# Transformer block with window pooling, rotary attention and product-key experts

A Trainium2 kernel in raw Bass, and a series of changes to it. Each change is traced through the code, then its result is given.

The kernel processes six 128-token tiles, four of a prompt and two of a sample, through a normalised input projection, window pooling, rotary attention, an output projection and a product-key expert layer. Matrix products in the projections and attention are computed by the tensor engine from high and low float32 parts, which ScalarE and VectorE produce by copying and subtracting. Each engine runs its own instruction stream, and every handover between engines is a counted semaphore written out by hand. SBUF is laid out at fixed word offsets, so several tensors share the same arena words at different phases, and the eight PSUM banks are reused in the same way. For attention, the keys and queries are transposed into PSUM bank pairs 6-7 and 4-5, split into high and low parts, and then multiplied per head half in `scores`.

## The inputs

The reference program's inputs, by name, type and shape:

~~~text
x_prompt: float32 [1, 512, 1024]
x_sample: float32 [1, 256, 1024]
norm1_g: float32 [1, 1024]
w_in: float32 [1, 1024, 1280]
pool_w: float32 [1, 4, 128, 128]
pool_scale: float32 [1, 512]
q_norm_g: float32 [1, 64]
k_norm_g: float32 [1, 64]
w_out: float32 [1, 1024, 1024]
norm2_g: float32 [1, 1024]
peer_wq: float32 [1, 1024, 2048]
peer_subkeys: float32 [1, 8, 2, 128, 128]
peer_u: float32 [1, 16384, 1024]
peer_v: float32 [1, 16384, 1024]
~~~

## The kernel

This version passes the check below. Parts that the changes do not touch are left out, as marked.

~~~python
import numpy as np
from contextlib import ExitStack
import concourse.bass as bass
from concourse import mybir
P = 128
D = 1024
KD = D // P
SEQ_TILES = ((0, 4), (4, 2))
TT = 6
TOK = TT * P
HALF = TOK // 2
WC = 256
N_WIN, N_WOUT, HEADS = 5, 4, 8
N_W = N_WIN + N_WOUT + HEADS
QK = 640
K_COL, V_COL, POOL_COL = 512, 640, 768
ZW = 1280
NK = 128
TOPK = 16
EPS = 1e-6
LOWEST = -3.4028234663852886e38
GRID_W, ROPE_HALF, ROPE_THETA = 64, 32, 10000.0
WINDOWS = (2, 4, 8, 16)
DT = 4
NDEN, NSPA = DT * P, (TT - DT) * P
BLK = 32
NBLK = NDEN // BLK
SG = 4
NG_DEN = NDEN // SG
CH = 8
RING = 6
DOTS = 2 * NK
SBUF0 = 16512
ITEMS = 2 * DOTS
PARTS = 8 * 15
def group_slab(g):
    return 8 + g * 105 // NG_DEN
def topk_slab(q):
    return q * 80 // PARTS
def dots_by(e):
    return min(5 * max(min(e - 6, 75), 0) // 3 + 11 * max(e - 81, 0) // 4, 243)
def items_by(e):
    return min(ITEMS, dots_by(NK - 1) + (ITEMS - dots_by(NK - 1)) * max(e - 1, 0) // 124)
def slab_at(i):
    return (NK - CH + i) % NK
GELU_LATE = min(e for e in range(NK) if items_by(e) >= DOTS) + 2
class Steps:
    def __init__(self, eng, sem):
        self.eng, self.sem, self.n = eng, sem, 0
    def did(self, instruction):
        instruction.then_inc(self.sem, 1)
        self.n += 1
        return self.n
    def settle(self):
        self.eng.wait_ge(self.sem, self.n)
    def step(self, instruction):
        self.did(instruction)
        self.settle()
    def rewind(self):
        self.settle()
        self.eng.sem_inc(self.sem, -self.n)
        self.n = 0
def build(nc, io):
    F32, F32R, U32 = mybir.dt.float32, mybir.dt.float32r, mybir.dt.uint32
    ALU, ACT, AX = mybir.AluOpType, mybir.ActivationFunctionType, mybir.AxisListType
    ds = bass.ds
    ctx = ExitStack()
    with ctx:
        def sb(name, words, dt=F32):
            return ctx.enter_context(nc.sbuf_tensor(name, [P, words], dt))
        def sem(name):
            return ctx.enter_context(nc.semaphore(name))
        def at(name, word, words, dt=F32):
            return nc.alloc_sbuf_tensor_at(name, [P, words], dt, offset=SBUF0 + 4 * word)
        FTh_ = at("feat_hi", 0, 6144, F32R)
        FTl_ = at("feat_lo", 6144, 6144, F32R)
        Wr_ = at("w_raw", 12288, 4096)
        Wh_ = at("w_hi", 16384, 4096, F32R)
        Wl_ = at("w_lo", 20480, 4096, F32R)
        A_ = at("arena_a", 24576, 17664)
        B_ = at("arena_b", 42240, 5760)
        KV_ = at("keys_values", 48000, 3840, F32R)
        vecs = at("vecs", 51840, 20)
        ident = at("ident", 51864, P)
        iota = at("iota", 51992, P)
        poolw = at("poolw", 52120, 4 * P)
        st = at("stats", 52632, 384)
        iu = at("index_u32", 53016, 192, U32)
        iu2 = at("topk_u32", 24576 + 9728, 512, U32)
        SP_ = at("sparse", 48000, 3840)
        eidx_ = at("expert_ids", 48000 + 2816, 256, U32)
        ring_a, ring_b, ring_c = at("ring_a", 4096, 2048), at("ring_b", 6144 + 4096, 2048), at("ring_c", 16384, 2048)
        ua_hi, ua_lo = at("ua_hi", 24576 + 13312, 1024, F32R), at("ua_lo", 24576 + 14336, 1024, F32R)
        vh_ = at("v_hi_slots", 24576 + 4096, 4096, F32R)
        vla_, vlb_ = at("v_lo_slots_a", 24576 + 8192, 2048, F32R), at("v_lo_slots_b", 24576 + 15360, 2048, F32R)
        Gb_ = at("gates_b", 0, 4096)
        yf_ = at("y_final", 6144, 4096)
        ps = ctx.enter_context(nc.psum_tensor("ps", [P, 8, 512], F32))
        def view(buf, at, *shape):
            n = int(np.prod(shape))
            v = buf[:, at:at + n]
            if len(shape) == 2:
                return v.rearrange("p (a b) -> p a b", a=shape[0])
            if len(shape) == 3:
                return v.rearrange("p (a b c) -> p a b c", a=shape[0], b=shape[1])
            if len(shape) == 4:
                return v.rearrange("p (a b c d) -> p a b c d", a=shape[0], b=shape[1], c=shape[2])
            return v
# ... lines 109 to 114 left out
        PTh, PTl = (view(w, 0, 2, 4, 2 * P) for w in (Wh_, Wl_))
        qpT = view(A_, 6144, 2, 2, TOK)
        xs = view(A_, 6144, TT, D)
        skT = view(A_, 15360, 16, P)
        xst = view(A_, 6144, KD, TOK)
        pooled = [B_[:, 0:TOK], B_[:, TOK:2 * TOK], B_[:, 0:TOK], A_[:, 1024:1024 + TOK]]
        zn = view(B_, 1536, 2, QK)
        rt = view(B_, 2816, 2, 320)
        rt_dve = view(A_, 0, 2, 320)
        gqk = B_[:, 3456:4096]
        band = view(B_, 4096, 2, 5, P)
        Pb = view(B_, 0, 4, 512)
        kTh, kTl = KV_[:, 0:TOK], KV_[:, TOK:2 * TOK]
        Vh, Vl = view(KV_, 2 * TOK, TT, 192), view(KV_, 2 * TOK + TT * 192, TT, 192)
        Vh2, Vl2 = (v.rearrange("p t (a b) -> p t a b", a=3)[:, :, 0:3:2, :] for v in (Vh, Vl))
        cos = view(B_, 5376, TT, 2, 16)
        sin = view(B_, 5568, TT, 2, 16)
        ss1, rs1, ss2, rs2, tmp6 = (st[:, 6 * i:6 * i + 6] for i in range(5))
        ss10, rs10, tmp10 = st[:, 32:92], st[:, 92:152], st[:, 152:212]
        nmax, rsum, rrec = st[:, 212:224], st[:, 224:236], st[:, 236:248]
        table_word, exp_word = st[:, 264:265], st[:, 265:266]
        ssum8, srec8 = st[:, 248:256], st[:, 256:264]
        def yt(t):
            return y[:, t, :] if t < DT else SP_[:, (t - DT) * D:(t - DT + 1) * D]
        FDh, FDl = view(FTh_, 0, KD, NDEN), view(FTl_, 0, KD, NDEN)
        FSh, FSl = view(FTh_, KD * NDEN, KD, NSPA), view(FTl_, KD * NDEN, KD, NSPA)
# ... lines 141 to 163 left out
        CV = view(B_, 2368, HEADS, TOPK)
        IDX = view(B_, 2496, 2, P)
        CE = view(B_, 2752, HEADS, TOPK)
# ... lines 167 to 213 left out
            sem(n) for n in ("s_read", "oh2_ok", "oh1_ok", "ohg_ok", "g_mm", "g_ev"))
        g_out = [sem(f"g_out{i}") for i in range(2)]
        ce_ok, ce_exp, gate_ok, gts_ok, par_tr, par_ev = (
            sem(n) for n in ("ce_ok", "ce_exp", "gate_ok", "gts_ok", "par_tr", "par_ev"))
        ids_ok = [sem(f"ids_ok{i}") for i in range(2)]
        row_in = [sem(f"row_in{i}") for i in range(RING)]
        item_ok, hid_gelu = sem("item_ok"), sem("hid_gelu")
        v_in = [sem(f"v_in{i}") for i in range(4)]
        gel_in = [sem(f"gel_in{i}") for i in range(4)]
        G_in = [sem(f"G_in{i}") for i in range(2)]
        a_mul, a_hi, a_lo, v_hi, v_lo, a_mm, acc_done, acc_ev, done = (
            sem(n) for n in ("a_mul", "a_hi", "a_lo", "v_hi", "v_lo", "a_mm", "acc_done", "acc_ev", "done"))
        dve_step, zero_v = sem("dve_step"), sem("zero_v")
        y_tiles = (4, 5, 0, 1, 2, 3)
        score_tiles = (4, 5, 0, 1, 2, 3)
        spilled = {1: 0, 2: 1, 3: 2, 5: 3}
        topk_tiles = (1, 2, 5, 3)
        softmax_tiles = (0, 4, 1, 2, 5, 3)
        softmax_step = {t: topk_slab(30 * i + 29) + 1 for i, t in enumerate(topk_tiles)}
        softmax_step[0] = softmax_step[4] = -1
        flip_slab = {t: softmax_step[t] + 3 if t else 5 for t in range(DT)}
        def groups_in(e):
            return [g for g in range(NG_DEN) if group_slab(g) == e]
        def parts_in(e):
            return [q for q in range(PARTS) if topk_slab(q) == e]
        def score_unit(q):
            return q // 15 * 4 + q % 15 // 3 if q % 15 < 12 and q % 15 % 3 == 0 else None
        x_tiles = [io["x_prompt"][0, P * t:P * t + P, :] for t in range(4)] + \
                  [io["x_sample"][0, P * t:P * t + P, :] for t in range(2)]
        out_tiles = [io["y_prompt"][0, P * t:P * t + P, :] for t in range(4)] + \
                    [io["y_sample"][0, P * t:P * t + P, :] for t in range(2)]
        smalls = [(ident[:, :], io["ident"]), (iota[:, :], io["iota"]),
                  (poolw[:, :], io["pool_w"]), (gqk, io["gqk"].partition_broadcast(P)),
                  (B_[:, 5376:5760], io["rope"])]
        s_dram, gel_dram, g_dram, y_dram = io["s_dram"], io["gel_dram"], io["g_dram"], io["y_dram"]
        groups = [(0, 0, 0), (1, 0, 0), (0, 0, 1), (0, 2, 0), (0, 2, 1), (1, 0, 1)]
        units = [(q, hh, t + i) for q, t, hh in groups for i in range(2)]
        last_group = [max(g for g, x in enumerate(groups) if x[0] == q) for q in range(2)]
        def rope_views(t, scratch):
            src = zn[:, t % 2, :].rearrange("p (g a i) -> p g a i", a=2, i=16)
            dst = qkr[:, t, :].rearrange("p (g a i) -> p g a i", a=2, i=16)
            c = cos[:, t, :, :].unsqueeze(1).to_broadcast([P, 10, 2, 16])
            s = sin[:, t, :, :].unsqueeze(1).to_broadcast([P, 10, 2, 16])
            ta, tb = (scratch[:, i, :].rearrange("p (h g i) -> p h g i", g=2, i=16) for i in range(2))
            lo, hi = (src[:, :, a, :].rearrange("p (h g) i -> p h g i", g=2) for a in range(2))
            dlo, dhi = (dst[:, :, a, :].rearrange("p (h g) i -> p h g i", g=2) for a in range(2))
            return ta, tb, ((lo, c, hi, s, ALU.subtract, dlo), (lo, s, hi, c, ALU.add, dhi))
        NG = len(units) // 2
        NU = len(units)
        def pe_split_product(out, lh, ll, rh, rl, first, last):
            nc.tensor.matmul(out, lh, rh, start=first, stop=False)
            nc.tensor.matmul(out, lh, rl, start=False, stop=False)
            return nc.tensor.matmul(out, ll, rh, start=False, stop=last)
        block = ctx.enter_context(nc.Block())
        @block.sync
        def _(sp):
            def load_xt(k):
                sp.dma_start(xst[:, k, :], io["xT"][:, k, :]).then_inc(xt_in[k], 16)
            def load_w(n, slot):
                sp.dma_start(Wr[:, slot, :, :], io["w_all"][ds(n, 1), :, :, :].squeeze(0)).then_inc(w_in[slot], 16)
# ... lines 274 to 285 left out
            for dst, src in smalls:
                sp.dma_start(dst, src).then_inc(small_in, 16)
            for gi in range(2):
                sp.dma_start(band[:, gi, :, :], io["band"][gi]).then_inc(band_in[gi], 16)
# ... lines 290 to 305 left out
            def load_u(e):
                sp.dma_start(ur[e % 3], io["uT"][e]).then_inc(u_in[e % 3], 16)
            sp.wait_ge(y_ev, 6 + 24)
            load_u(0)
            def load_scores(i):
                t, h = topk_tiles[i // 8], i % 8
                sp.dma_start(s_in[:, i % 2, :, :], s_dram[h, :, spilled[t], :].rearrange("p (a b) -> p a b", a=2)
                             ).then_inc(s_load[i % 2], 16)
# ... lines 314 to 334 left out
            def load_v(e):
                sp.dma_start(vr[:, e % 4, :], io["v"][slab_at(e)]).then_inc(v_in[e % 4], 16)
            def load_gel(e):
                sp.dma_start(gel2[:, e % 4, :], gel_dram[slab_at(e)]).then_inc(gel_in[e % 4], 16)
            def load_gates(c, piece):
                b0 = 4 * piece
                sp.dma_start(G2[c % 2][:, b0:b0 + 4, :, :],
                             g_dram[slab_at(CH * c) // CH, :, b0:b0 + 4, :].rearrange("p b (e t) -> p b e t", e=CH)
                             ).then_inc(G_in[c % 2], 16)
# ... lines 344 to 394 left out
            for half in range(2):
                cols = slice(512 * half, 512 * half + 512)
                sp.wait_ge(acc_ev, 2 * DT - 1 + half)
                sp.dma_start(out_tiles[DT - 1][:, cols], yf[:, DT - 1, cols]).then_inc(done, 16)
            sp.wait_ge(done, 16 * (TT + 1))
        @block.scalar
        def _(act):
            act.sem_inc(exp_ok, 3)
            act.sem_inc(z_ev, 6)
            def w_split_hi(n):
                act.wait_ge(w_in[n % 2], 16 * (n // 2 + 1))
                if 2 <= n < 2 + N_WIN:
                    act.wait_ge(z_mm, 6 * (n - 1))
                elif n >= 2:
                    act.wait_ge(y_mm, 6 * (n - 1 - N_WIN))
                nc.scalar.activation(Wh[:, n % 2, :, :], Wr[:, n % 2, :, :], ACT.Copy).then_inc(w_hi, 1)
            act.dma_start(vecs[:, :], io["vecs"]).then_inc(vec_in, 16)
            act.dma_start(xst[:, 0, :], io["xT"][:, 0, :]).then_inc(xt_in[0], 16)
            act.wait_ge(w_half, 16)
            nc.scalar.activation(Wh[:, 0, 0:4, :], Wr[:, 0, 0:4, :], ACT.Copy).then_inc(w_half_hi, 1)
            act.wait_ge(vec_in, 16)
            for k in range(KD):
                if k == 2:
                    act.wait_ge(w_in[0], 16)
                    nc.scalar.activation(Wh[:, 0, 4:8, :], Wr[:, 0, 4:8, :], ACT.Copy).then_inc(w_hi, 1)
                act.wait_ge(xt_in[k], 16)
                nc.scalar.activation(FTh[:, k, :], xst[:, k, :], ACT.Copy, scale=g1[:, k:k + 1]).then_inc(ft_hi, 1)
            w_split_hi(1)
            act.wait_ge(warm, 1)
            for t in range(3):
                act.wait_ge(x_in[t], 16)
                if t:
                    act.wait_ge(sq1, t)
                nc.scalar.activation(ps[:, 6:8, :], y[:, t, :].rearrange("p (a b) -> p a b", a=2), ACT.Square,
                                     accum_out=ss1[:, t:t + 1]).then_inc(sq1, 1)
            act.wait_ge(var1, 1)
            nc.scalar.activation(rs1, tmp6, ACT.Sqrt).then_inc(root1, 1)
            act.wait_ge(rstd1_ok, 1)
            def z_out(c):
                for t in range(TT):
                    if c == 3 and t == 1:
                        act.wait_ge(var10, 1)
                        nc.scalar.activation(rs10, tmp10, ACT.Sqrt).then_inc(root10, 1)
                    act.wait_ge(z_mm, 6 * c + t + 1)
                    nc.scalar.activation(z[:, t, c * WC:(c + 1) * WC], ps[:, t, 0:WC], ACT.Copy,
                                         scale=rs1[:, t:t + 1]).then_inc(z_ev, 1)
            for c in range(N_WIN):
# ... lines 442 to 444 left out
            def pooled_out(gi):
                for q, (t0, n) in enumerate(SEQ_TILES):
                    act.wait_ge(pool_mm, 2 * gi + q + 1)
                    if gi >= 2:
                        act.wait_ge(mix_mm, 2 * (gi - 2) + q + 1)
                    nc.scalar.activation(pooled[gi][:, t0 * P:(t0 + n) * P], ps[:, q + (6 if gi == 3 else 0), 0:n * P],
                                         ACT.Copy).then_inc(pool_ev, 1)
            def mix_out(gi):
                for q, (t0, n) in enumerate(SEQ_TILES):
                    act.wait_ge(mix_mm, 2 * gi + q + 1)
                    nc.scalar.activation(FTh[:, 4 + gi, t0 * P:(t0 + n) * P], ps[:, q + (6 if gi == 3 else 2), 0:n * P],
                                         ACT.Copy, scale=pool_scale[:, gi:gi + 1]).then_inc(mix_hi, 1)
            def flip_out(r):
                act.wait_ge(qk_tr, r + 1)
                dst, b, ok = (kTh, 6, k_hi) if r == 0 else (FTh[:, r - 1, :], 6 - 2 * (r % 2), q_hi)
                nc.scalar.activation(dst[:, 0:512], ps[:, b, :], ACT.Copy).then_inc(ok, 1)
                nc.scalar.activation(dst[:, 512:768], ps[:, b + 1, 0:256], ACT.Copy).then_inc(ok, 1)
            nc.scalar.activation(exp_word, vecs[:, 0:1], ACT.Exp)
            act.wait_ge(zero_v, 2)
            nc.scalar.activation(Vh2, z[:, :, V_COL:V_COL + P].rearrange("p t (a b) -> p t a b", a=2),
                                 ACT.Copy).then_inc(v_parts, 1)
            pooled_out(0)
            flip_out(0)
            flip_out(1)
            pooled_out(1)
            mix_out(0)
            flip_out(2)
            pooled_out(2)
            mix_out(1)
# ... lines 474 to 476 left out
            def pt_out(j, u):
                n = SEQ_TILES[units[u][0]][1]
                if u % 2 == 0:
                    act.wait_ge(pv_mm, j * NG + (u // 2 + 1))
                act.wait_ge(p_tr, j * NU + (u + 5))
                nc.scalar.activation(PTh[:, u // 2 % 2, 0:n, (u % 2) * P:(u % 2 + 1) * P],
                                     ps[:, 3 + u % 3, 0:n * P].rearrange("p (a b) -> p a b", a=n),
                                     ACT.Copy).then_inc(pt_hi, 1)
            def o_out(j, q):
                t0, n = SEQ_TILES[q]
                act.wait_ge(pv_mm, j * NG + (last_group[q] + 3))
                nc.scalar.activation(FTh[:, ds(j, 1), t0 * P:(t0 + n) * P].squeeze(1), ps[:, 6 + q, 0:n * P],
                                     ACT.Copy).then_inc(o_hi, 1)
            def pair(j, first=False):
                for u, (q, hh, t) in enumerate(units):
# ... lines 492 to 516 left out
            def flipped(i):
                k = i % 8
                act.wait_ge(xn_tr, i + 1)
                nc.scalar.activation(FSh[:, k, :] if i < 8 else FDh[:, k, :],
                                     ps[:, 4 + i % 4, 0:NSPA if i < 8 else NDEN], ACT.Copy,
                                     scale=g2[:, k:k + 1]).then_inc(xn_hi, 1)
            for i, t in enumerate(y_tiles):
# ... lines 524 to 526 left out
                act.wait_ge(y_ev, 6 + 18 + i + 1)
                nc.scalar.activation(xs[:, t, :], yt(t), ACT.Square, accum_out=ss2[:, t:t + 1]).then_inc(sq2, 1)
            act.wait_ge(var2, 1)
            nc.scalar.activation(rs2, tmp6, ACT.Sqrt).then_inc(root2, 1)
# ... lines 531 to 533 left out
            for t in (0, 2):
                nc.scalar.activation(xs[:, t, :], yt(t), ACT.Copy, scale=rs2[:, t:t + 1]).then_inc(xs_act, 1)
            for i in range(8, 16):
                flipped(i)
            act.dma_start(y_dram.rearrange("t p d -> p t d"), y[:, 0:DT, :]).then_inc(y_out, 16)
            w_split_hi(10)
            def q_out(h, n):
                act.wait_ge(qp_mm, 4 * h + n + 1)
                dst = qpT[:, h % 2, n % 2, :]
                nc.scalar.activation(dst[:, NDEN:TOK] if n < 2 else dst[:, 0:NDEN],
                                     ps[:, n, 0:NSPA if n < 2 else NDEN], ACT.Copy).then_inc(qp_ev, 1)
            def score_out(h, i):
                t, b = score_tiles[i], 4 + (6 * h + i) % 4
# ... lines 547 to 552 left out
            def u_split_hi(e):
                act.wait_ge(u_in[e % 3], 16 * (e // 3 + 1))
                nc.scalar.activation(uh[e % 3], ur[e % 3], ACT.Copy).then_inc(u_hi, 1)
            for h in range(HEADS):
                if h >= 2:
# ... lines 558 to 572 left out
                if h + 11 < N_W:
                    act.wait_ge(w_in[(h + 11) % 2], 16 * ((h + 11) // 2 + 1))
                    act.wait_ge(qp_mm, 4 * h + 4)
                    nc.scalar.activation(Wh[:, (h + 11) % 2, :, :], Wr[:, (h + 11) % 2, :, :],
                                         ACT.Copy).then_inc(w_hi, 1)
                if h == 5:
                    u_split_hi(0)
# ... lines 580 to 595 left out
            def gates_out(g):
                b = g // 8
                act.wait_ge(g_mm, g + 1)
                if g % 8 == 0 and b >= 2:
                    act.wait_ge(g_out[b % 2], 64 * (b // 2))
                nc.scalar.activation(Gst[:, b % 2, :, (g % 8) * SG:(g % 8 + 1) * SG], G_ps[g % 2],
                                     ACT.Copy).then_inc(g_ev, 1)
            def exp_of(t):
                act.wait_ge(ce_ok, softmax_tiles.index(t) + 1)
                e = gts[:, t - DT, :, :] if t >= DT else CE
                nc.scalar.activation(e, e, ACT.Exp).then_inc(ce_exp, 1)
            def v_split_hi(e):
                act.wait_ge(v_in[e % 4], 16 * (e // 4 + 1))
                nc.scalar.activation(vh[:, e % 4, :], vr[:, e % 4, :], ACT.Copy).then_inc(v_hi, 1)
            def a_split_hi(e):
                act.wait_ge(a_mul, e + 1)
                nc.scalar.activation(Ah[:, e % 2, :], Aw[:, e % 2, :], ACT.Copy).then_inc(a_hi, 1)
            def store_g(b, piece):
                c0 = 4 * piece
                act.wait_ge(g_ev, 8 * b + 8)
                act.dma_start(g_dram[c0:c0 + 4, :, b, :].rearrange("c p x -> p c x"),
                              Gst[:, b % 2, CH * c0:CH * (c0 + 4), :].rearrange("p (c e) t -> p c (e t)", c=4)
                              ).then_inc(g_out[b % 2], 16)
# ... lines 619 to 650 left out
            def gelu_hid(chunk):
                act.wait_ge(item_ok, DOTS if chunk else 192)
                h_ = hid[:, 1, 64:P] if chunk else SP_[:, 2560:2752]
                nc.scalar.activation(h_, h_, ACT.Gelu).then_inc(hid_gelu, 1)
            for e in range(NK):
# ... lines 656 to 660 left out
                    v_split_hi(e + 3)
                if e + 7 < NK:
                    act.wait_ge(v_lo, e + 4)
                    act.dma_start(vr[:, (e + 7) % 4, :], io["v"][slab_at(e + 7)]).then_inc(v_in[(e + 7) % 4], 16)
                if e == 4:
                    gelu_hid(0)
                if e == GELU_LATE:
                    gelu_hid(1)
        @block.gpsimd
        def _(pool):
            for v in (Vh, Vl):
                nc.gpsimd.memset(v.bitcast(F32), 0.0).then_inc(zero_v, 1)
            steps = Steps(pool, rope_step)
            for t in range(0, TT, 2):
                pool.wait_ge(zn_ok, t // 2 + 1)
                ta, tb, turns = rope_views(t, rt)
                for a, c, b, s, op, dst in turns:
                    steps.did(nc.gpsimd.tensor_tensor(ta, a, c, ALU.mult))
                    steps.step(nc.gpsimd.tensor_tensor(tb, b, s, ALU.mult))
                    ins = nc.gpsimd.tensor_tensor(dst, ta, tb, op)
                    if op == ALU.subtract:
                        steps.step(ins)
                ins.then_inc(rope_ok, 1)
                pool.wait_ge(rope_ok, t // 2 + 1)
            def scale(j):
                for u, (q, hh, t) in enumerate(units):
                    n = SEQ_TILES[q][1]
                    pool.wait_ge(sum_inv, j * NU + (u + 1))
                    nc.gpsimd.tensor_tensor(Pb[:, u % 4, 0:n * P], Pb[:, u % 4, 0:n * P],
                                            rrec[:, u:u + 1].to_broadcast([P, n * P]), ALU.mult).then_inc(p_ok, 1)
            with pool.Fori(0, 4) as j:
                scale(j)
            pool.wait_ge(rstd2_ok, 1)
            pool.wait_ge(qp_mm, 4)
            pool.wait_ge(g2_in, 16)
            for s in range(2):
                nc.gpsimd.tensor_tensor(xg[:, s, :], yt(DT + s), g2r, ALU.mult).then_inc(xg_mul, 1)
                pool.wait_ge(xg_mul, s + 1)
                nc.gpsimd.tensor_tensor(xg[:, s, :], xg[:, s, :], rs2[:, DT + s:DT + s + 1].to_broadcast([P, D]),
                                        ALU.mult).then_inc(xg_ok, 1)
            v_rows = io["v"].rearrange("a b d -> (a b) d")
            def gather(n):
                m = n % DOTS
                if n < DOTS:
                    s, j = m // P, m % P
                    if j % 64 == 0:
                        pool.wait_ge(ids_ok[s], j // 64 + 1)
                else:
                    s, j = m % 2, m // 2
                if n >= RING:
                    pool.wait_ge(item_ok, n - RING + 1)
                nc.gpsimd.indirect_dma_start(
                    out=ring[n % RING], out_offset=None, in_=io["u_rows"] if n < DOTS else v_rows,
                    in_offset=bass.IndirectOffsetOnAxis(ap=eidx[:, s, j:j + 1], axis=0)).then_inc(row_in[n % RING], 16)
            pool.wait_ge(qp_mm, 4 * HEADS)
            before_v = dots_by(NK - 1)
            for n in range(before_v + 2):
                gather(n)
            sent = before_v + 2
            for e in range(NK):
                while sent < min(ITEMS, items_by(e) + 3):
                    gather(sent)
                    sent += 1
        @block.vector
        def _(dve):
# ... lines 726 to 730 left out
            def w_split_lo(n):
                dve.wait_ge(w_hi, n + 1)
                tt(Wl[:, n % 2, :, :], Wr[:, n % 2, :, :], Wh[:, n % 2, :, :].bitcast(F32),
                   ALU.subtract).then_inc(w_lo, 1)
            def newton(r, root, a, tmp, ok):
                dve.wait_ge(root, 1)
                steps.step(nc.vector.reciprocal(r, r))
                steps.step(tt(tmp[1], r, r, ALU.mult))
                steps.step(tt(tmp[1], tmp[1], a, ALU.mult))
                steps.step(ts(tmp[1], tmp[1], -0.5, 1.5, ALU.mult, ALU.add))
                return tt(r, r, tmp[1], ALU.mult)
            dve.wait_ge(w_half_hi, 1)
            tt(Wl[:, 0, 0:4, :], Wr[:, 0, 0:4, :], Wh[:, 0, 0:4, :].bitcast(F32), ALU.subtract).then_inc(w_half_lo, 1)
            for k in range(KD):
                if k == 2:
# ... lines 746 to 749 left out
                nc.vector.scalar_tensor_tensor(FTl[:, k, :], xst[:, k, :], g1[:, k:k + 1],
                                               FTh[:, k, :].bitcast(F32), ALU.mult, ALU.subtract).then_inc(ft_lo, 1)
            w_split_lo(1)
            for t in range(3, TT):
# ... lines 754 to 759 left out
            dve.wait_ge(sq1_dve, 3)
            ts(tmp6, ss1, 1.0 / D, EPS, ALU.mult, ALU.add).then_inc(var1, 1)
            newton(rs1, root1, tmp6, (None, ss1), None).then_inc(rstd1_ok, 1)
            for n in range(2, 4):
# ... lines 764 to 793 left out
            def mix_rest(gi):
                for q, (t0, n) in enumerate(SEQ_TILES):
                    dve.wait_ge(mix_hi, 2 * gi + q + 1)
                    nc.vector.scalar_tensor_tensor(
                        FTl[:, 4 + gi, t0 * P:(t0 + n) * P], ps[:, q + (6 if gi == 3 else 2), 0:n * P],
                        pool_scale[:, gi:gi + 1],
                        FTh[:, 4 + gi, t0 * P:(t0 + n) * P].bitcast(F32), ALU.mult, ALU.subtract).then_inc(mix_lo, 1)
            def q_rest(r):
                for i, (b, c) in enumerate(((0, 512), (1, 256))):
                    dve.wait_ge(q_hi, 2 * (r - 1) + i + 1)
                    tt(FTl[:, r - 1, b * 512:b * 512 + c], ps[:, 6 - 2 * (r % 2) + b, 0:c],
                       FTh[:, r - 1, b * 512:b * 512 + c].bitcast(F32), ALU.subtract).then_inc(q_lo, 1)
            dve.wait_ge(v_parts, 1)
            tt(Vl2, z[:, :, V_COL:V_COL + P].rearrange("p t (a b) -> p t a b", a=2), Vh2.bitcast(F32),
               ALU.subtract).then_inc(v_parts, 1)
            for b, c in ((0, 512), (1, 256)):
                dve.wait_ge(k_hi, b + 1)
                tt(kTl[:, b * 512:b * 512 + c], ps[:, 6 + b, 0:c], kTh[:, b * 512:b * 512 + c].bitcast(F32),
                   ALU.subtract).then_inc(k_lo, 1)
            q_rest(1)
            mix_rest(0)
            q_rest(2)
            mix_rest(1)
            q_rest(3)
            mix_rest(2)
            q_rest(4)
            def row_max(j, u):
                n = SEQ_TILES[units[u][0]][1]
                dve.wait_ge(qk_mm, j * NU + (u + 1))
                nc.vector.tensor_reduce(nmax[:, u:u + 1], ps[:, u % 3, 0:n * P], AX.X, ALU.max,
                                        negate=True).then_inc(max_ok, 1)
            def pt_rest(j, u):
                n = SEQ_TILES[units[u][0]][1]
                g, cols = u // 2 % 2, slice((u % 2) * P, (u % 2 + 1) * P)
                dve.wait_ge(pt_hi, j * NU + (u + 1))
                tt(PTl[:, g, 0:n, cols], ps[:, 3 + u % 3, 0:n * P].rearrange("p (a b) -> p a b", a=n),
                   PTh[:, g, 0:n, cols].bitcast(F32), ALU.subtract).then_inc(pt_lo, 1)
            def o_rest(j, q):
                t0, n = SEQ_TILES[q]
                dve.wait_ge(o_hi, j * 2 + (q + 1))
                tt(FTl[:, ds(j, 1), t0 * P:(t0 + n) * P].squeeze(1), ps[:, 6 + q, 0:n * P],
                   FTh[:, ds(j, 1), t0 * P:(t0 + n) * P].squeeze(1).bitcast(F32), ALU.subtract).then_inc(o_lo, 1)
            def pair(j, first=False):
                if first:
# ... lines 838 to 862 left out
            def flipped_rest(i):
                k, n = i % 8, NSPA if i < 8 else NDEN
                hi, lo = (FSh, FSl) if i < 8 else (FDh, FDl)
                dve.wait_ge(xn_hi, i + 1)
                nc.vector.scalar_tensor_tensor(lo[:, k, :], ps[:, 4 + i % 4, 0:n], g2[:, k:k + 1],
                                               hi[:, k, :].bitcast(F32), ALU.mult, ALU.subtract).then_inc(xn_lo, 1)
            for c in range(N_WOUT):
                for i, t in enumerate(y_tiles):
                    dve.wait_ge(y_mm, 6 * c + i + 1)
                    cols = slice(c * WC, (c + 1) * WC)
                    tt(yt(t)[:, cols], yt(t)[:, cols], ps[:, t, 0:WC], ALU.add).then_inc(y_ev, 1)
                if c < 3:
                    w_split_lo(7 + c)
# ... lines 876 to 908 left out
            def topk_2(ci, cv):
                steps.settle()
                steps.did(nc.vector.max_index(ci[:, 0:8], cv[:, 0:8], comb))
                steps.did(nc.vector.match_replace(comb_cut, cv[:, 0:8], comb, LOWEST))
                steps.settle()
                steps.step(nc.vector.max(cv[:, 8:16], comb_cut))
                steps.did(nc.vector.max_index(ci[:, 8:16], cv[:, 8:16], comb_cut))
# ... lines 916 to 924 left out
            def decode(p, idx):
                steps.settle()
                steps.step(tt(eq, jf[:, p, :, :].unsqueeze(3).to_broadcast([P, 4, TOPK, TOPK]),
                              iota[:, 0:TOPK].unsqueeze(1).unsqueeze(1).to_broadcast([P, 4, TOPK, TOPK]),
                              ALU.is_equal))
                steps.step(tt(eq, eq, sif[:, :, p, :].unsqueeze(2).to_broadcast([P, 4, TOPK, TOPK]), ALU.mult))
                steps.did(nc.vector.tensor_reduce(idx.rearrange("p (h k) -> p h k", h=4), eq, AX.X, ALU.add))
            def best(t, h):
                return CV[:, h, :] if t < DT else cvs[:, t - DT, h, :]
            def keys_of(t, p, quad):
                cols = slice(64 * quad, 64 * quad + 64)
                return IDX[:, p, cols] if t < DT else idxs[:, t - DT, p, cols]
            def expert_ids(t, quad):
                s, cols = t - DT, slice(64 * quad, 64 * quad + 64)
                steps.settle()
                nc.vector.scalar_tensor_tensor(eidx[:, s, cols], idxs[:, s, 0, cols], float(NK), idxs[:, s, 1, cols],
                                               ALU.mult, ALU.add).then_inc(ids_ok[s], 1)
            def u_split_lo(e):
                dve.wait_ge(u_hi, e + 1)
                tt(ul[e % 3], ur[e % 3], uh[e % 3].bitcast(F32), ALU.subtract).then_inc(u_lo, 1)
            def topk_now(t, h):
                b = t // 4
# ... lines 947 to 961 left out
            for h in range(HEADS):
# ... lines 963 to 966 left out
                if h + 11 < N_W:
                    dve.wait_ge(w_hi, h + 12)
                    tt(Wl[:, (h + 11) % 2, :, :], Wr[:, (h + 11) % 2, :, :],
                       Wh[:, (h + 11) % 2, :, :].bitcast(F32), ALU.subtract).then_inc(w_lo, 1)
                if h == 7:
                    u_split_lo(2)
                topk_now(0, h)
            steps.rewind()
            def softmax_first(t):
                src, e = (cvs[:, t - DT, :, :], gts[:, t - DT, :, :]) if t >= DT else (CV, CE)
                if 1 <= t < DT:
                    dve.wait_ge(par_tr, t)
                tt(e, src, src[:, :, 0:1].to_broadcast([P, HEADS, TOPK]), ALU.subtract).then_inc(ce_ok, 1)
            def softmax_rest(t):
                e = gts[:, t - DT, :, :] if t >= DT else CE
                dve.wait_ge(ce_exp, softmax_tiles.index(t) + 1)
                steps.step(nc.vector.tensor_reduce(ssum8, e, AX.X, ALU.add))
                steps.step(nc.vector.reciprocal(srec8, ssum8))
                tt(e, e, srec8.unsqueeze(2).to_broadcast([P, HEADS, TOPK]), ALU.mult
                   ).then_inc(gts_ok if t >= DT else gate_ok, 1)
# ... lines 987 to 995 left out
            def take_params(t):
                dve.wait_ge(par_tr, t + 1)
                if t >= 2:
                    dve.wait_ge(ohg_ok, 32 * (t - 1))
                nc.vector.tensor_copy(par[:, t % 2, :, :],
                                      ps[:, 6, 0:384].rearrange("p (a b) -> p a b", a=3)).then_inc(par_ev, 1)
# ... lines 1002 to 1022 left out
            def dot(n):
                s, j = n // P, n % P
                dve.wait_ge(row_in[n % RING], 16 * (n // RING + 1))
                nc.vector.scalar_tensor_tensor(ring[n % RING], ring[n % RING], 1.0, xg[:, s, :], ALU.mult, ALU.mult,
                                               accum_out=hid[:, s, j:j + 1]).then_inc(item_ok, 1)
            def weighted_add(n):
                s, j = n % 2, (n - DOTS) // 2
                dve.wait_ge(row_in[n % RING], 16 * (n // RING + 1))
                if n >= DOTS + 2:
                    dve.wait_ge(item_ok, n - 1)
                nc.vector.scalar_tensor_tensor(yt(DT + s), ring[n % RING], hid[:, s, j:j + 1], yt(DT + s),
                                               ALU.mult, ALU.add).then_inc(item_ok, 1)
            def weights_of(chunk):
                dve.wait_ge(gts_ok, 2)
                dve.wait_ge(hid_gelu, chunk + 1)
                flat = SP_[:, 2304 + 192:2560] if chunk else SP_[:, 2304:2304 + 192]
                h_ = SP_[:, 2560 + 192:2816] if chunk else SP_[:, 2560:2560 + 192]
                steps.step(tt(h_, h_, flat, ALU.mult))
            def v_split_lo(e):
                dve.wait_ge(v_hi, e + 1)
                tt(vl[e % 4], vr[:, e % 4, :], vh[:, e % 4, :].bitcast(F32), ALU.subtract).then_inc(v_lo, 1)
            def weigh(e):
                if e < CH:
# ... lines 1046 to 1056 left out
            def a_split_lo(e):
                dve.wait_ge(a_hi, e + 1)
                tt(Al[:, e % 2, :], Aw[:, e % 2, :], Ah[:, e % 2, :].bitcast(F32), ALU.subtract).then_inc(a_lo, 1)
            softmax_first(0)
            softmax_first(4)
# ... lines 1062 to 1119 left out
            for i in range(2 * DT):
                t, cols = i // 2, slice((i % 2) * 512, (i % 2 + 1) * 512)
                dve.wait_ge(acc_done, i + 1)
                tt(yf[:, t, cols], yf[:, t, cols], ps[:, (i + 4) % 8, :], ALU.add).then_inc(acc_ev, 1)
        @block.tensor
        def _(pe):
            mm = nc.tensor.matmul
            pe.sem_inc(p_tr, 4)
            pe.sem_inc(pv_mm, 2)
            pe.wait_ge(zero_v, 2)
            for i in range(18):
                last = mm(ps[:, 7, :], KV_[:, 2 * TOK:2 * TOK + P], KV_[:, 2 * TOK:2 * TOK + 512], start=True, stop=True)
            last.then_inc(warm, 1)
            pe.wait_ge(w_half_lo, 1)
            for k in range(KD):
# ... lines 1135 to 1152 left out
            def windows(gi):
# ... lines 1154 to 1156 left out
                for q, (t0, n) in enumerate(SEQ_TILES):
                    if gi:
                        pe.wait_ge(pool_ev, 2 * (gi - 1) + q + 1)
                    for t in range(n):
                        srcs = [(s, 3 if s < t else 4 if s > t else 0 if t == 0 else 2 if t == n - 1 else 1)
                                for s in range(max(t - 1, 0), min(t + 2, n))]
                        for m, (s, kind) in enumerate(srcs):
                            last = mm(ps[:, q + (6 if gi == 3 else 0), t * P:(t + 1) * P],
                                      z[:, t0 + s, POOL_COL + gi * P:POOL_COL + (gi + 1) * P],
                                      band[:, gi % 2, kind, :], start=m == 0, stop=m == len(srcs) - 1)
                    last.then_inc(pool_mm, 1)
            def group_map(gi):
                for q, (t0, n) in enumerate(SEQ_TILES):
                    pe.wait_ge(pool_ev, 2 * gi + q + 1)
                    if gi:
                        pe.wait_ge(mix_lo, 2 * (gi - 1) + q + 1)
                    mm(ps[:, q + (6 if gi == 3 else 2), 0:n * P], poolw[:, gi * P:(gi + 1) * P],
                       pooled[gi][:, t0 * P:(t0 + n) * P], start=True, stop=True).then_inc(mix_mm, 1)
            def flip_qk(r):
                if r == 2:
                    pe.wait_ge(k_lo, 2)
                elif r >= 3:
                    pe.wait_ge(q_lo, 2 * (r - 2))
                col = K_COL if r == 0 else (r - 1) * P
                for t in range(TT):
                    last = nc.tensor.transpose(ps[:, 6 - 2 * (r % 2) + t // 4, (t % 4) * P:(t % 4 + 1) * P],
                                               qkr[:, t, col:col + P], ident[:, :])
                last.then_inc(qk_tr, 1)
            pe.wait_ge(small_in, 16 * len(smalls))
            pe.wait_ge(z_ev, 6 + 30)
            windows(0)
            pe.wait_ge(rope_ok, TT // 2)
            pe.wait_ge(rope_dve, TT // 2)
            flip_qk(0)
            flip_qk(1)
            windows(1)
            group_map(0)
            flip_qk(2)
            windows(2)
            group_map(1)
            flip_qk(3)
            group_map(2)
            flip_qk(4)
            pe.wait_ge(k_lo, 2)
            pe.wait_ge(q_lo, 2)
            def scores(j, u):
                q, hh, t = units[u]
                t0, n = SEQ_TILES[q]
                rows, cols = slice(64 * hh, 64 * hh + 64), slice((t0 + t) * P, (t0 + t + 1) * P)
                keys = slice(t0 * P, (t0 + n) * P)
                pe.wait_ge(exp_ok, j * NU + (u + 1))
                pe_split_product(ps[:, u % 3, 0:n * P], FTh[rows, j, cols], FTl[rows, j, cols], kTh[rows, keys],
                                 kTl[rows, keys], True, True).then_inc(qk_mm, 1)
            def flip(j, u):
                n = SEQ_TILES[units[u][0]][1]
                pe.wait_ge(p_ok, j * NU + (u + 1))
                pe.wait_ge(pt_lo, j * NU + (u + 1))
                for s in range(n):
                    last = nc.tensor.transpose(ps[:, 3 + u % 3, s * P:(s + 1) * P],
                                               Pb[:, u % 4, s * P:(s + 1) * P], ident[:, :])
                last.then_inc(p_tr, 1)
            def values(j, g):
                q, hh, t = units[2 * g]
                t0, n = SEQ_TILES[q]
                pe.wait_ge(pt_lo, j * NU + (2 * g + 5))
                pe.wait_ge(o_lo, j * 2 + (q + 1))
# ... lines 1223 to 1335 left out
            def flip_params(t):
                if t == 0:
                    pe.wait_ge(s_ev, 6 * HEADS)
                else:
                    pe.wait_ge(par_ev, t)
                pe.wait_ge(gate_ok, t + 1)
                for n in range(2):
                    nc.tensor.transpose(ps[:, 6, n * P:(n + 1) * P], IDX[:, n, :], ident[:, :])
                nc.tensor.transpose(ps[:, 6, 2 * P:3 * P], B_[:, 2752:2880], ident[:, :]).then_inc(par_tr, 1)
            for e in range(NK):
                pe.wait_ge(u_lo, e + 1)
# ... lines 1347 to 1380 left out
def tables():
# ... lines 1382 to 1397 left out
    return dict(ident=np.eye(P, dtype=f), iota=np.tile(np.arange(P, dtype=f), (P, 1)),
                rope=np.ascontiguousarray(rope), band=band)
def kernel(**inputs):
# ... lines 1401 to 1411 left out
    data = dict(
# ... lines 1413 to 1416 left out
        gqk=np.concatenate([np.tile(a["q_norm_g"][0], 8), np.tile(a["k_norm_g"][0], 2)]),
# ... lines 1418 to 1428 left out
    io = {k: nc.dram_tensor("in_" + k, v.shape, f32, kind="ExternalInput").ap() for k, v in data.items()}
    scratch = dict(s_dram=(HEADS, P, 4, 256), g_dram=(NK // CH, P, NBLK, CH * BLK), gel_dram=(NK, P, NDEN), y_dram=(DT, P, D))
    io.update({k: nc.dram_tensor(k, s, f32, kind="Internal").ap() for k, s in scratch.items()})
    outs = dict(y_prompt=(1, 512, D), y_sample=(1, 256, D))
    io.update({k: nc.dram_tensor(k, s, f32, kind="ExternalOutput").ap() for k, s in outs.items()})
# ... lines 1434 to 1437 left out
~~~

## The check

Each version is built for the chip and then run in the instruction-level simulator with its race detector on. The run must end, and the outputs must be finite and agree with the reference within bounds. A version can fail by a data race (a PSUM bank conflict among them), a semaphore race, a deadlock, NaN or inf, wrong values, a read of memory that it has not written, or a refusal by the build. The simulator fills memory that was never written with NaN and refuses most reads of bytes that still belong to an earlier tile.

## Change 1, to the kernel above

~~~diff
--- before.py
+++ after.py
@@ -80,6 +80,7 @@
         A_ = at("arena_a", 24576, 17664)
         B_ = at("arena_b", 42240, 5760)
         KV_ = at("keys_values", 48000, 3840, F32R)
+        KP_ = at("keys_padded", 24576 + 2048, 3072, F32R)
         vecs = at("vecs", 51840, 20)
         ident = at("ident", 51864, P)
         iota = at("iota", 51992, P)
@@ -124,7 +125,7 @@
         gqk = B_[:, 3456:4096]
         band = view(B_, 4096, 2, 5, P)
         Pb = view(B_, 0, 4, 512)
-        kTh, kTl = KV_[:, 0:TOK], KV_[:, TOK:2 * TOK]
+        k_padded = view(KP_, 0, 2, 2, TOK)
         Vh, Vl = view(KV_, 2 * TOK, TT, 192), view(KV_, 2 * TOK + TT * 192, TT, 192)
         Vh2, Vl2 = (v.rearrange("p t (a b) -> p t a b", a=3)[:, :, 0:3:2, :] for v in (Vh, Vl))
         cos = view(B_, 5376, TT, 2, 16)
@@ -223,7 +224,7 @@
         G_in = [sem(f"G_in{i}") for i in range(2)]
         a_mul, a_hi, a_lo, v_hi, v_lo, a_mm, acc_done, acc_ev, done = (
             sem(n) for n in ("a_mul", "a_hi", "a_lo", "v_hi", "v_lo", "a_mm", "acc_done", "acc_ev", "done"))
-        dve_step, zero_v = sem("dve_step"), sem("zero_v")
+        dve_step, zero_v, zero_k = sem("dve_step"), sem("zero_v"), sem("zero_k")
         y_tiles = (4, 5, 0, 1, 2, 3)
         score_tiles = (4, 5, 0, 1, 2, 3)
         spilled = {1: 0, 2: 1, 3: 2, 5: 3}
@@ -456,9 +457,16 @@
                                          ACT.Copy, scale=pool_scale[:, gi:gi + 1]).then_inc(mix_hi, 1)
             def flip_out(r):
                 act.wait_ge(qk_tr, r + 1)
-                dst, b, ok = (kTh, 6, k_hi) if r == 0 else (FTh[:, r - 1, :], 6 - 2 * (r % 2), q_hi)
-                nc.scalar.activation(dst[:, 0:512], ps[:, b, :], ACT.Copy).then_inc(ok, 1)
-                nc.scalar.activation(dst[:, 512:768], ps[:, b + 1, 0:256], ACT.Copy).then_inc(ok, 1)
+                if r == 0:
+                    for b, c in ((0, 512), (1, 256)):
+                        for hh in range(2):
+                            rows = slice(64 * hh, 64 * hh + 64)
+                            nc.scalar.activation(k_padded[rows, 0, hh, b * 512:b * 512 + c], ps[rows, 6 + b, 0:c],
+                                                 ACT.Copy).then_inc(k_hi, 1)
+                    return
+                dst, b = FTh[:, r - 1, :], 6 - 2 * (r % 2)
+                nc.scalar.activation(dst[:, 0:512], ps[:, b, :], ACT.Copy).then_inc(q_hi, 1)
+                nc.scalar.activation(dst[:, 512:768], ps[:, b + 1, 0:256], ACT.Copy).then_inc(q_hi, 1)
             nc.scalar.activation(exp_word, vecs[:, 0:1], ACT.Exp)
             act.wait_ge(zero_v, 2)
             nc.scalar.activation(Vh2, z[:, :, V_COL:V_COL + P].rearrange("p t (a b) -> p t a b", a=2),
@@ -670,6 +678,9 @@
         def _(pool):
             for v in (Vh, Vl):
                 nc.gpsimd.memset(v.bitcast(F32), 0.0).then_inc(zero_v, 1)
+            pool.wait_ge(var1, 1)
+            nc.gpsimd.memset(k_padded[64:P, :, 0, :].bitcast(F32), 0.0).then_inc(zero_k, 1)
+            nc.gpsimd.memset(k_padded[0:64, :, 1, :].bitcast(F32), 0.0).then_inc(zero_k, 1)
             steps = Steps(pool, rope_step)
             for t in range(0, TT, 2):
                 pool.wait_ge(zn_ok, t // 2 + 1)
@@ -807,9 +818,11 @@
             tt(Vl2, z[:, :, V_COL:V_COL + P].rearrange("p t (a b) -> p t a b", a=2), Vh2.bitcast(F32),
                ALU.subtract).then_inc(v_parts, 1)
             for b, c in ((0, 512), (1, 256)):
-                dve.wait_ge(k_hi, b + 1)
-                tt(kTl[:, b * 512:b * 512 + c], ps[:, 6 + b, 0:c], kTh[:, b * 512:b * 512 + c].bitcast(F32),
-                   ALU.subtract).then_inc(k_lo, 1)
+                dve.wait_ge(k_hi, 2 * b + 2)
+                for hh in range(2):
+                    rows, cols = slice(64 * hh, 64 * hh + 64), slice(b * 512, b * 512 + c)
+                    tt(k_padded[rows, 1, hh, cols], ps[rows, 6 + b, 0:c], k_padded[rows, 0, hh, cols].bitcast(F32),
+                       ALU.subtract).then_inc(k_lo, 1)
             q_rest(1)
             mix_rest(0)
             q_rest(2)
@@ -1174,7 +1187,7 @@
                        pooled[gi][:, t0 * P:(t0 + n) * P], start=True, stop=True).then_inc(mix_mm, 1)
             def flip_qk(r):
                 if r == 2:
-                    pe.wait_ge(k_lo, 2)
+                    pe.wait_ge(k_lo, 4)
                 elif r >= 3:
                     pe.wait_ge(q_lo, 2 * (r - 2))
                 col = K_COL if r == 0 else (r - 1) * P
@@ -1197,16 +1210,16 @@
             flip_qk(3)
             group_map(2)
             flip_qk(4)
-            pe.wait_ge(k_lo, 2)
+            pe.wait_ge(k_lo, 4)
+            pe.wait_ge(zero_k, 2)
             pe.wait_ge(q_lo, 2)
             def scores(j, u):
                 q, hh, t = units[u]
                 t0, n = SEQ_TILES[q]
-                rows, cols = slice(64 * hh, 64 * hh + 64), slice((t0 + t) * P, (t0 + t + 1) * P)
-                keys = slice(t0 * P, (t0 + n) * P)
+                cols, keys = slice((t0 + t) * P, (t0 + t + 1) * P), slice(t0 * P, (t0 + n) * P)
                 pe.wait_ge(exp_ok, j * NU + (u + 1))
-                pe_split_product(ps[:, u % 3, 0:n * P], FTh[rows, j, cols], FTl[rows, j, cols], kTh[rows, keys],
-                                 kTl[rows, keys], True, True).then_inc(qk_mm, 1)
+                pe_split_product(ps[:, u % 3, 0:n * P], FTh[:, j, cols], FTl[:, j, cols], k_padded[:, 0, hh, keys],
+                                 k_padded[:, 1, hh, keys], True, True).then_inc(qk_mm, 1)
             def flip(j, u):
                 n = SEQ_TILES[units[u][0]][1]
                 pe.wait_ge(p_ok, j * NU + (u + 1))
~~~

The change replaces kTh and kTl with k_padded in arena_a, one copy per head half whose other 64 rows GpSimd zeroes, and makes scores contract over all 128 partitions. Two things are to be checked: whether the keys_padded words hold no other live data from var1 until the last scores, and whether zero_k and k_lo order every write of k_padded before scores reads it.

`KP_` takes words 2048 to 5119 of arena_a. Of the printed views of `A_`, `rt_dve` ends at word 639, `pooled[3]` fills 1024 to 1791 and `xst` starts at 6144. `var1` comes after the sums of the `y` tiles in `ss1`. No printed line puts other data there before the last scores.

The two memsets raise `zero_k` to 2 and the four subtractions raise `k_lo` to 4. The tensor engine waits for both counts ahead of `scores`, so that order holds.

What decides lies on GpSimd's own queue. Partitions are dealt to its cores from an instruction's start partition. The memset of `k_padded[64:P, :, 0, :]` gives partitions 64-79 to core 0, while the 128-partition `nc.gpsimd.tensor_tensor(ta, a, c, ALU.mult)` gives them to core 4. The Trainium skill's page "GPSIMD Engine Reference" states that consecutive Pool instructions are no barrier between cores. The only wait between, `pool.wait_ge(zn_ok, t // 2 + 1)`, does not count the memsets. Core 4, idle in both memsets, can write partitions 64-79 beside core 0, and two cores writing the same 16 partitions at one time is a race whatever the words.

Verdict: it fails with a data race.

Result: the version failed with a data race.

~~~text
RaceCondition: Serialization hazard (Pool instruction with Q7 core 0 writing SBUF partitions 64-79 then Pool instruction with Q7 core 4 writing SBUF partitions 64-79): the earlier instruction is Pool instruction #7 and engine Pool is only synchronized with Pool instructions through #6 when the current instruction issues; two Q7 cores both reading, or both writing, the same 16 SBUF partitions at the same time can corrupt data and hang the Pool engine (seen on trn2 hardware). Make the Pool engine wait for the earlier instruction's completion before it issues the current one.
Earlier instruction:
I-5062 :  PL Memset wait:S[var1]>=1 out=[dt.float32@keys_padded_57_set+196608:[[3072, 64], [1536, 2], [1, 768]]] mode=Const constant=0  update:S[zero_k]++1
Current instruction:
[cut]
~~~

## Change 2, to the kernel above

~~~diff
--- before.py
+++ after.py
@@ -80,6 +80,7 @@
         A_ = at("arena_a", 24576, 17664)
         B_ = at("arena_b", 42240, 5760)
         KV_ = at("keys_values", 48000, 3840, F32R)
+        KP_ = at("keys_padded", 24576 + 2048, 3072, F32R)
         vecs = at("vecs", 51840, 20)
         ident = at("ident", 51864, P)
         iota = at("iota", 51992, P)
@@ -124,7 +125,7 @@
         gqk = B_[:, 3456:4096]
         band = view(B_, 4096, 2, 5, P)
         Pb = view(B_, 0, 4, 512)
-        kTh, kTl = KV_[:, 0:TOK], KV_[:, TOK:2 * TOK]
+        k_padded = view(KP_, 0, 2, 2, TOK)
         Vh, Vl = view(KV_, 2 * TOK, TT, 192), view(KV_, 2 * TOK + TT * 192, TT, 192)
         Vh2, Vl2 = (v.rearrange("p t (a b) -> p t a b", a=3)[:, :, 0:3:2, :] for v in (Vh, Vl))
         cos = view(B_, 5376, TT, 2, 16)
@@ -223,7 +224,7 @@
         G_in = [sem(f"G_in{i}") for i in range(2)]
         a_mul, a_hi, a_lo, v_hi, v_lo, a_mm, acc_done, acc_ev, done = (
             sem(n) for n in ("a_mul", "a_hi", "a_lo", "v_hi", "v_lo", "a_mm", "acc_done", "acc_ev", "done"))
-        dve_step, zero_v = sem("dve_step"), sem("zero_v")
+        dve_step, zero_v, zero_k = sem("dve_step"), sem("zero_v"), sem("zero_k")
         y_tiles = (4, 5, 0, 1, 2, 3)
         score_tiles = (4, 5, 0, 1, 2, 3)
         spilled = {1: 0, 2: 1, 3: 2, 5: 3}
@@ -456,9 +457,16 @@
                                          ACT.Copy, scale=pool_scale[:, gi:gi + 1]).then_inc(mix_hi, 1)
             def flip_out(r):
                 act.wait_ge(qk_tr, r + 1)
-                dst, b, ok = (kTh, 6, k_hi) if r == 0 else (FTh[:, r - 1, :], 6 - 2 * (r % 2), q_hi)
-                nc.scalar.activation(dst[:, 0:512], ps[:, b, :], ACT.Copy).then_inc(ok, 1)
-                nc.scalar.activation(dst[:, 512:768], ps[:, b + 1, 0:256], ACT.Copy).then_inc(ok, 1)
+                if r == 0:
+                    for b, c in ((0, 512), (1, 256)):
+                        for hh in range(2):
+                            rows = slice(64 * hh, 64 * hh + 64)
+                            nc.scalar.activation(k_padded[rows, 0, hh, b * 512:b * 512 + c], ps[rows, 6 + b, 0:c],
+                                                 ACT.Copy).then_inc(k_hi, 1)
+                    return
+                dst, b = FTh[:, r - 1, :], 6 - 2 * (r % 2)
+                nc.scalar.activation(dst[:, 0:512], ps[:, b, :], ACT.Copy).then_inc(q_hi, 1)
+                nc.scalar.activation(dst[:, 512:768], ps[:, b + 1, 0:256], ACT.Copy).then_inc(q_hi, 1)
             nc.scalar.activation(exp_word, vecs[:, 0:1], ACT.Exp)
             act.wait_ge(zero_v, 2)
             nc.scalar.activation(Vh2, z[:, :, V_COL:V_COL + P].rearrange("p t (a b) -> p t a b", a=2),
@@ -670,6 +678,10 @@
         def _(pool):
             for v in (Vh, Vl):
                 nc.gpsimd.memset(v.bitcast(F32), 0.0).then_inc(zero_v, 1)
+            pool.wait_ge(var1, 1)
+            nc.gpsimd.memset(k_padded[64:P, :, 0, :].bitcast(F32), 0.0).then_inc(zero_k, 1)
+            nc.gpsimd.memset(k_padded[0:64, :, 1, :].bitcast(F32), 0.0).then_inc(zero_k, 1)
+            pool.wait_ge(zero_k, 2)
             steps = Steps(pool, rope_step)
             for t in range(0, TT, 2):
                 pool.wait_ge(zn_ok, t // 2 + 1)
@@ -807,9 +819,11 @@
             tt(Vl2, z[:, :, V_COL:V_COL + P].rearrange("p t (a b) -> p t a b", a=2), Vh2.bitcast(F32),
                ALU.subtract).then_inc(v_parts, 1)
             for b, c in ((0, 512), (1, 256)):
-                dve.wait_ge(k_hi, b + 1)
-                tt(kTl[:, b * 512:b * 512 + c], ps[:, 6 + b, 0:c], kTh[:, b * 512:b * 512 + c].bitcast(F32),
-                   ALU.subtract).then_inc(k_lo, 1)
+                dve.wait_ge(k_hi, 2 * b + 2)
+                for hh in range(2):
+                    rows, cols = slice(64 * hh, 64 * hh + 64), slice(b * 512, b * 512 + c)
+                    tt(k_padded[rows, 1, hh, cols], ps[rows, 6 + b, 0:c], k_padded[rows, 0, hh, cols].bitcast(F32),
+                       ALU.subtract).then_inc(k_lo, 1)
             q_rest(1)
             mix_rest(0)
             q_rest(2)
@@ -1197,16 +1211,16 @@
             flip_qk(3)
             group_map(2)
             flip_qk(4)
-            pe.wait_ge(k_lo, 2)
+            pe.wait_ge(k_lo, 4)
+            pe.wait_ge(zero_k, 2)
             pe.wait_ge(q_lo, 2)
             def scores(j, u):
                 q, hh, t = units[u]
                 t0, n = SEQ_TILES[q]
-                rows, cols = slice(64 * hh, 64 * hh + 64), slice((t0 + t) * P, (t0 + t + 1) * P)
-                keys = slice(t0 * P, (t0 + n) * P)
+                cols, keys = slice((t0 + t) * P, (t0 + t + 1) * P), slice(t0 * P, (t0 + n) * P)
                 pe.wait_ge(exp_ok, j * NU + (u + 1))
-                pe_split_product(ps[:, u % 3, 0:n * P], FTh[rows, j, cols], FTl[rows, j, cols], kTh[rows, keys],
-                                 kTl[rows, keys], True, True).then_inc(qk_mm, 1)
+                pe_split_product(ps[:, u % 3, 0:n * P], FTh[:, j, cols], FTl[:, j, cols], k_padded[:, 0, hh, keys],
+                                 k_padded[:, 1, hh, keys], True, True).then_inc(qk_mm, 1)
             def flip(j, u):
                 n = SEQ_TILES[units[u][0]][1]
                 pe.wait_ge(p_ok, j * NU + (u + 1))
~~~

The change moves the keys into k_padded, with zeroed opposite halves and full-partition scores, and makes the k_lo count four, awaited before scores. Two things are to be checked: whether the keys_padded words are free of other data from var1 until the last scores, and whether the k_lo wait in flip_qk(2) covers every VectorE read of banks 6 and 7 before its transposes write them.

`KP_` takes words 2048 to 5119 of arena_a. Among the printed views of `A_`, `rt_dve` ends at 639, `pooled[3]` fills 1024 to 1791 and `xst` starts at 6144. No printed line puts other data there between `var1` and the last scores.

VectorE now makes four subtractions: after `k_hi` at 2 it reads bank 6 twice, and after `k_hi` at 4 it reads bank 7 twice. `flip_qk(2)` still has `pe.wait_ge(k_lo, 2)`, which covers the bank 6 pair and, through it, only ScalarE's first two copies. The earlier printed waits in `windows(1)` and `group_map(0)` are for `pool_ev` at 1 and 2, raised by `pooled_out(0)` before `flip_out(0)`.

The transposes for t = 4 and 5 write bank 7. ScalarE's copy for b = 1, hh = 0 can still be reading partitions 0-63 there. The Trainium skill's page "PSUM — Partial Sum Buffer" states that such a pair collides without arbitration. VectorE's bank 7 reads are uncovered too, but they come after ScalarE's copies. The later `pe.wait_ge(k_lo, 4)` stands behind `flip_qk(4)`, after the race.

Verdict: it fails with a data race.

Result: the version failed with a data race.

~~~text
PsumBankConflict: PSUM bank conflict (core 0): PE WRITE(ps) and the earlier Activation READ(ps) both use PSUM bank 7, partitions 0-31, and nothing orders them: the earlier instruction is Activation instruction #59 and engine PE is only synchronized with Activation instructions through #58. Two engines may not access one 2048-byte PSUM bank within the same 32-partition quadrant at the same time, reads included and whether or not their bytes overlap (here partitions 0-63 on Activation and 0-127 on PE): the bank is one single-ported RAM per partition and the hardware does not arbitrate. On trn2 the NEFF runs to completion and NRT reports TRAINIUM_NC_ERROR_TYPE_PSUM_COLLISION (NRT_EXEC_COMPLETED_WITH_ERR, code 1004), a colliding read can return corrupted data and a colliding Activation or DVE write is mostly dropped; measured for every pairing of a PE write, an Activation read or write and a DVE read or write in one block, clean across quadrants and across banks. Order the two with a semaphore wait, or put them on different banks. (neuron-cc's scheduler fences such pairs, in a pass concourse does not run; Tile serializes the accesses to each PSUM bank.)
[cut]
~~~

## Change 3, to the kernel above

~~~diff
--- before.py
+++ after.py
@@ -80,6 +80,7 @@
         A_ = at("arena_a", 24576, 17664)
         B_ = at("arena_b", 42240, 5760)
         KV_ = at("keys_values", 48000, 3840, F32R)
+        KP_ = at("keys_padded", 24576 + 2048, 3072, F32R)
         vecs = at("vecs", 51840, 20)
         ident = at("ident", 51864, P)
         iota = at("iota", 51992, P)
@@ -124,7 +125,7 @@
         gqk = B_[:, 3456:4096]
         band = view(B_, 4096, 2, 5, P)
         Pb = view(B_, 0, 4, 512)
-        kTh, kTl = KV_[:, 0:TOK], KV_[:, TOK:2 * TOK]
+        k_padded = view(KP_, 0, 2, 2, TOK)
         Vh, Vl = view(KV_, 2 * TOK, TT, 192), view(KV_, 2 * TOK + TT * 192, TT, 192)
         Vh2, Vl2 = (v.rearrange("p t (a b) -> p t a b", a=3)[:, :, 0:3:2, :] for v in (Vh, Vl))
         cos = view(B_, 5376, TT, 2, 16)
@@ -223,7 +224,7 @@
         G_in = [sem(f"G_in{i}") for i in range(2)]
         a_mul, a_hi, a_lo, v_hi, v_lo, a_mm, acc_done, acc_ev, done = (
             sem(n) for n in ("a_mul", "a_hi", "a_lo", "v_hi", "v_lo", "a_mm", "acc_done", "acc_ev", "done"))
-        dve_step, zero_v = sem("dve_step"), sem("zero_v")
+        dve_step, zero_v, zero_k = sem("dve_step"), sem("zero_v"), sem("zero_k")
         y_tiles = (4, 5, 0, 1, 2, 3)
         score_tiles = (4, 5, 0, 1, 2, 3)
         spilled = {1: 0, 2: 1, 3: 2, 5: 3}
@@ -456,9 +457,16 @@
                                          ACT.Copy, scale=pool_scale[:, gi:gi + 1]).then_inc(mix_hi, 1)
             def flip_out(r):
                 act.wait_ge(qk_tr, r + 1)
-                dst, b, ok = (kTh, 6, k_hi) if r == 0 else (FTh[:, r - 1, :], 6 - 2 * (r % 2), q_hi)
-                nc.scalar.activation(dst[:, 0:512], ps[:, b, :], ACT.Copy).then_inc(ok, 1)
-                nc.scalar.activation(dst[:, 512:768], ps[:, b + 1, 0:256], ACT.Copy).then_inc(ok, 1)
+                if r == 0:
+                    for b, c in ((0, 512), (1, 256)):
+                        for hh in range(2):
+                            rows = slice(64 * hh, 64 * hh + 64)
+                            nc.scalar.activation(k_padded[rows, 0, hh, b * 512:b * 512 + c], ps[rows, 6 + b, 0:c],
+                                                 ACT.Copy).then_inc(k_hi, 1)
+                    return
+                dst, b = FTh[:, r - 1, :], 6 - 2 * (r % 2)
+                nc.scalar.activation(dst[:, 0:512], ps[:, b, :], ACT.Copy).then_inc(q_hi, 1)
+                nc.scalar.activation(dst[:, 512:768], ps[:, b + 1, 0:256], ACT.Copy).then_inc(q_hi, 1)
             nc.scalar.activation(exp_word, vecs[:, 0:1], ACT.Exp)
             act.wait_ge(zero_v, 2)
             nc.scalar.activation(Vh2, z[:, :, V_COL:V_COL + P].rearrange("p t (a b) -> p t a b", a=2),
@@ -670,6 +678,10 @@
         def _(pool):
             for v in (Vh, Vl):
                 nc.gpsimd.memset(v.bitcast(F32), 0.0).then_inc(zero_v, 1)
+            pool.wait_ge(var1, 1)
+            nc.gpsimd.memset(k_padded[64:P, :, 0, :].bitcast(F32), 0.0).then_inc(zero_k, 1)
+            nc.gpsimd.memset(k_padded[0:64, :, 1, :].bitcast(F32), 0.0).then_inc(zero_k, 1)
+            pool.wait_ge(zero_k, 2)
             steps = Steps(pool, rope_step)
             for t in range(0, TT, 2):
                 pool.wait_ge(zn_ok, t // 2 + 1)
@@ -807,9 +819,11 @@
             tt(Vl2, z[:, :, V_COL:V_COL + P].rearrange("p t (a b) -> p t a b", a=2), Vh2.bitcast(F32),
                ALU.subtract).then_inc(v_parts, 1)
             for b, c in ((0, 512), (1, 256)):
-                dve.wait_ge(k_hi, b + 1)
-                tt(kTl[:, b * 512:b * 512 + c], ps[:, 6 + b, 0:c], kTh[:, b * 512:b * 512 + c].bitcast(F32),
-                   ALU.subtract).then_inc(k_lo, 1)
+                dve.wait_ge(k_hi, 2 * b + 2)
+                for hh in range(2):
+                    rows, cols = slice(64 * hh, 64 * hh + 64), slice(b * 512, b * 512 + c)
+                    tt(k_padded[rows, 1, hh, cols], ps[rows, 6 + b, 0:c], k_padded[rows, 0, hh, cols].bitcast(F32),
+                       ALU.subtract).then_inc(k_lo, 1)
             q_rest(1)
             mix_rest(0)
             q_rest(2)
@@ -1174,7 +1188,7 @@
                        pooled[gi][:, t0 * P:(t0 + n) * P], start=True, stop=True).then_inc(mix_mm, 1)
             def flip_qk(r):
                 if r == 2:
-                    pe.wait_ge(k_lo, 2)
+                    pe.wait_ge(k_lo, 4)
                 elif r >= 3:
                     pe.wait_ge(q_lo, 2 * (r - 2))
                 col = K_COL if r == 0 else (r - 1) * P
@@ -1202,11 +1216,10 @@
             def scores(j, u):
                 q, hh, t = units[u]
                 t0, n = SEQ_TILES[q]
-                rows, cols = slice(64 * hh, 64 * hh + 64), slice((t0 + t) * P, (t0 + t + 1) * P)
-                keys = slice(t0 * P, (t0 + n) * P)
+                cols, keys = slice((t0 + t) * P, (t0 + t + 1) * P), slice(t0 * P, (t0 + n) * P)
                 pe.wait_ge(exp_ok, j * NU + (u + 1))
-                pe_split_product(ps[:, u % 3, 0:n * P], FTh[rows, j, cols], FTl[rows, j, cols], kTh[rows, keys],
-                                 kTl[rows, keys], True, True).then_inc(qk_mm, 1)
+                pe_split_product(ps[:, u % 3, 0:n * P], FTh[:, j, cols], FTl[:, j, cols], k_padded[:, 0, hh, keys],
+                                 k_padded[:, 1, hh, keys], True, True).then_inc(qk_mm, 1)
             def flip(j, u):
                 n = SEQ_TILES[units[u][0]][1]
                 pe.wait_ge(p_ok, j * NU + (u + 1))
~~~

The change moves the keys into k_padded with GpSimd-zeroed halves, raises the k_lo wait in flip_qk(2) to 4, and makes scores contract over all 128 partitions. Two things are to be checked: whether the tensor engine's existing waits order both zero_k memsets before scores, and whether all four k_lo writes are complete before scores reads k_padded.

`KP_` takes words 2048 to 5119 of arena_a, where no printed line puts other data from `var1` to the last `scores`. GpSimd issues the two memsets, each with `.then_inc(zero_k, 1)`, and then `pool.wait_ge(zero_k, 2)` before the rope loop. That loop runs for t = 0, 2 and 4 and raises `rope_ok` once per trip, so `rope_ok` cannot leave 0 until both memsets have completed. The same wait keeps the cores of the rope loop from writing beside those of the memsets. The tensor engine has `pe.wait_ge(rope_ok, TT // 2)`, a count of 3, ahead of `flip_qk(0)`, and `scores` comes later in the same stream. The zero rows are therefore in place, without a direct wait on `zero_k`.

ScalarE's four copies raise `k_hi` to 4. VectorE waits for 2, subtracts for both halves of bank 6, waits for 4 and subtracts for both halves of bank 7, which raises `k_lo` from 0 to 4. `flip_qk(2)` holds at `pe.wait_ge(k_lo, 4)`, so all high and low parts are written before it, and all reads of banks 6 and 7 are finished. The remaining `pe.wait_ge(k_lo, 2)` after `flip_qk(4)` is already met and loosens nothing. The copies and the memsets touch opposite halves, so they never overlap.

Verdict: it passes the check.

Result: the version passed the check.
